# A change to a kernel

A Trainium2 kernel in raw Bass. Each change is traced through the code before it is run; then its result is given, and at the end why.

## The inputs

From the reference program:

~~~python
D_MODEL = 1024
BATCH = 1
SEQ = 256
DEPTH = 2
N_MIXERS = 2
ROPE_THETA = 500000.0
ROT_DIM = 16
Q_BLOCK = 128
NORM_EPS = 1e-6
NEG_INF = -1e30
DA_HEAD_DIM = 64
DA_V_DIM = 2 * DA_HEAD_DIM
DA_HEADS = D_MODEL // DA_V_DIM
NSA_HEAD_DIM = 64
NSA_HEADS = D_MODEL // NSA_HEAD_DIM
NSA_KV_GROUPS = 2
NSA_HEADS_PER_GROUP = NSA_HEADS // NSA_KV_GROUPS
NSA_CMP_BLOCK = 32
NSA_CMP_STRIDE = 16
NSA_CMP_HIDDEN = 4 * NSA_HEAD_DIM
NSA_SEL_BLOCK = 64
NSA_TOP_N = 16
NSA_WINDOW = 512
NSA_FORCE = 1e4
NSA_IN_DIM = NSA_HEADS * NSA_HEAD_DIM + 6 * NSA_KV_GROUPS * NSA_HEAD_DIM + 3 * NSA_HEADS
MOE_GROUPS = 4
MOE_EXPERTS_PER_GROUP = 8
MOE_EXPERTS = MOE_GROUPS * MOE_EXPERTS_PER_GROUP
MOE_TOP_K = 2
MOE_HIDDEN = D_MODEL // 4
GRID_W = 64
ROPE_THETA_2 = 10000.0
EPS = 1e-6
PLE_DIM = 256
MLA_HEADS = 8
MLA_Q_LORA = 256
MLA_KV_LORA = 128
MLA_NOPE = 64
MLA_ROPE = 32
MLA_V = 64
GLA_HEADS = 4
GLA_DK = 64
GLA_DV = 128
GLA_GATE_RANK = 16
GLA_GATE_NORM = 16.0
GLA_CHUNK = 64
def setup_inputs(seed=0):
    out = dict(first_inputs(seed))
    for name, value in second_inputs(seed + 1).items():
        if name != "x":
            out[name + "_2"] = value
    return out
def setup_inputs(seed=0):
    import zlib
    import numpy as np
    out = dict(_drawn_inputs(seed))
    spreads = {}
    factors = {'diff_lambda': 6.576,
     'diff_subln_g': 3.99,
     'nsa_cmp_pos': 8.0,
     'nsa_cmp_b1': 8.0,
     'moe_b_group': 8.0,
     'moe_b_expert': 6.658,
     'mla_q_norm_2': 8.0,
     'mla_kv_norm_2': 8.0,
     'gla_gate_w_fwd_2': 4.258,
     'gla_gate_b_fwd_2': 8.0,
     'gla_gate_w_bwd_2': 4.289,
     'gla_gate_b_bwd_2': 8.0,
     'gla_norm_2': 8.0,
     'gqa_q_norm_2': 8.0,
     'gqa_k_norm_2': 8.0,
     'ple_gate_b_2': 8.0}
    for name, (base, spread) in spreads.items():
        noise = np.random.default_rng([zlib.crc32(name.encode()), seed]).standard_normal(out[name].shape)
        drawn = base * np.exp(spread * noise) if base else spread * noise
        out[name] = __import__('jax').numpy.asarray(drawn.astype(out[name].dtype))
    for name, factor in factors.items():
        out[name] = (out[name] * factor).astype(out[name].dtype)
    return out
~~~

## The kernel

This version passes the check below. Parts that the changes do not touch are left out, as marked.

~~~python
import itertools
import math
from contextlib import ExitStack
import numpy as np
import concourse.bass as bass
from concourse import mybir
F32 = mybir.dt.float32
BF16 = mybir.dt.bfloat16
I32 = mybir.dt.int32
U32 = mybir.dt.uint32
ALU = mybir.AluOpType
ACT = mybir.ActivationFunctionType
AX = mybir.AxisListType.X
P = 128
T = 256
TT = T // P
D = 1024
C = D // P
EPS = 1e-6
NEG = 1e30
# ... lines 21 to 25 left out
NSA_Q = 1024
NCMP = T // 16 - 1
# ... lines 28 to 39 left out
def _layout():
    at = 0
    for name, n in (("ident", P), ("ones", P), ("mean", P), ("ones64", P), ("rot16", P), ("rot64", P), ("rot_mla", P),
                    ("before", P), ("tri_f", P), ("tri_b", P), ("iota", P), ("slots", 3 * P),
                    ("slot_col", E1_GROUPS), ("spill", E1), ("first", E1), ("bump", E1), ("limits", T // BLK), ("pair", E1_GROUPS // 2),
                    ("cos_m", T), ("sin_m", T), ("cos_g", T), ("sin_g", T),
                    ("fold", 2 * NCMP), ("cmp_ok", TT * NCMP), ("cmp_bd", 2), ("inv_freq", 1)):
        CONST[name] = (at, n)
        at += n
    return at
N_CONST = _layout()
N_PARAMS, N_LATE = 21, 20
ADA_FIRST = 2
ADA_STEP = {"diff": (0, 1, 2, 3, 4, 5), "nsa": (1, 5, 9, 13)}
ADA_X = {"diff": 0, "nsa": 6}
def shape_constants():
    c = np.zeros((P, N_CONST), np.float32)
    def put(name, a):
        at, n = CONST[name]
        c[:a.shape[0], at:at + n] = a
    def rotation(size, base, half, parts):
# ... lines 61 to 114 left out
def program(nc, A, out):
    ctx = ExitStack()
    with ctx:
        sems = {}
        def S(name):
            if name not in sems:
                sems[name] = ctx.enter_context(nc.semaphore(name))
            return sems[name]
        def sb(name, shape, dt=F32):
            return ctx.enter_context(nc.sbuf_tensor(name, shape, dt))
        ps = ctx.enter_context(nc.psum_tensor("ps", [P, 8, 512], F32))
# ... lines 126 to 128 left out
        hT = sb("hT", [P, C, T])
        qT = sb("qT", [P, C, T])
# ... lines 131 to 133 left out
        yT = sb("yT", [P, C, T])
        sqb = sb("sqb", [P, 1024])
# ... lines 136 to 152 left out
        gates = sb("gates", [P, TT, 48])
        rt = sb("rt", [P, 1100])
# ... lines 155 to 165 left out
        def K(name, parts=P):
            at, n = CONST[name]
            return cst[0:parts, at:at + n]
# ... lines 169 to 202 left out
        jobs = []
# ... lines 204 to 212 left out
        def job(W, k, cols, mm, evac, new=True, last=True, need=None, eng="act"):
            if new:
                n_slot[0] += 1
            jobs.append(dict(W=W, k=k, cols=cols, mm=mm, evac=evac, new=new, last=last,
                             slot=n_slot[0] - 1, need=need, eng=eng, n=len(jobs)))
            return len(jobs) - 1
        def mm_T(src, k, pieces):
            def f(w, bank):
                return [[(ps[r0:r0 + m, bank, o0:o0 + T], w[:, kk, c0:c0 + m], src[:, kk, :]) for kk in range(k)]
                        for c0, m, r0, o0 in pieces]
            return f
        def mm_V(src, k, cols, c0=0, n=None):
            n = n or cols
            def f(w, bank):
                return [[(ps[:, bank, tt * n:(tt + 1) * n], src[:, kk, tt * P:(tt + 1) * P], w[:, kk, c0:c0 + n])
                         for kk in range(k)] for tt in range(TT)]
            return f
        def copy_to(*pairs, func=ACT.Copy):
            def f(bank):
                for src, dst in pairs:
                    last = nc.scalar.activation(dst, src(bank), func)
                return last
            return f
        def whole(bank):
            return ps[:, bank, :]
        def pair_dst(buf, s):
            return buf[:, 2 * s:2 * s + 2, :].rearrange("p c t -> p (c t)")
        def dense(W, src, dst, n, need):
            return [job(W[:, 256 * s:256 * s + 256], 8, 256,
                        mm_T(src, 8, [(0, P, 0, 0), (P, P, 0, T)]),
                        copy_to((whole, pair_dst(dst, s))), need=need) for s in range(n)]
        ropes = []
        ph = {}
# ... lines 246 to 252 left out
        def out_jobs(W, need):
            return [job(W[:, 256 * s:256 * s + 256], 8, 256, mm_T(oT, 8, [(0, P, 0, 0), (P, P, 0, T)]),
                        s, need=need, eng="dve") for s in range(4)]
        for _ in ADA_STEP["diff"]:
            ada_reserve()
        ph["diff_out"] = len(jobs)
        out_jobs(A["diff_w_out"][0], "attention")
        slot_moe = {0: n_slot[0]}
# ... lines 261 to 267 stand in the diff
        def twice(dst):
# ... lines 269 to 275 stand in the diff
                                       mm_T(hT, 8, [(0, P, 0, 0)]),
                                       copy_to((lambda b: ps[:, b, 0:T], vTb[which])))
        for t in range(2):
# ... lines 279 to 295 stand in the diff
                    return [[(ps[32 * (j % 4):32 * (j % 4) + 32, bank, 0:256], blk[:, t, 8 * half + j, :], w[:, j, :],
# ... lines 297 to 302 stand in the diff
            return gk
        job(A["nsa_cmp_w2"][0, 0], 2, 64, f,
            copy_to((lambda b: ps[0:64, b, 0:2 * NCMP].rearrange("p (g n) -> p g n", g=2), kcmp[0:64, :, 0, :]),
                    (lambda b: ps[64:P, b, 0:2 * NCMP].rearrange("p (g n) -> p g n", g=2), kcmp[64:P, :, 1, :])),
            need=("gelu", 1))
        def f(w, bank):
            return [[(ps[:, bank, 64 * g:64 * g + 64],
                      gh8[:, m, g, :, :].rearrange("p o n -> p (o n)"),
                      w[:, m, 0:64]) for m in range(2)] for g in range(2)]
# ... lines 312 to 318 stand in the diff
        out_jobs(A["nsa_w_out"][0], "attention")
        slot_moe[1] = n_slot[0]
        n_slot[0] += 12 * E1_GROUPS
        ph["even"] = len(jobs)
        ew = A["w_in_even_2"][0]
        scr = yT[:, :, :].rearrange("p c t -> p (c t)")
# ... lines 325 to 361 left out
        for tt in range(TT):
# ... lines 363 to 416 left out
        span = {a: range(ph[a], ph[b]) for a, b in zip(phases, phases[1:])}
        acts_before, res_no, part_no = {}, {}, {}
# ... lines 419 to 422 left out
        acts_before[len(jobs)] = sum(x["eng"] == "act" for x in jobs)
# ... lines 424 to 435 left out
        def await_need(eng, need):
            name, value = evacuated(need[1]) if need[0] == "job" else need
            eng.wait_ge(S(name), value)
        cd, sd = cosd[:, 0, :], cosd[:, 1, :]
        for s in range(8):
# ... lines 441 to 451 stand in the diff
            ropes.append((pair_dst(qT, s), 2, 0, 96, K("rot_mla"), K("cos_m"), K("sin_m"), ("job", ev_uq + s)))
        r_odd = len(ropes)
        def odd_pair(s):
            return (kT, s) if s < 2 else (qT, s - 2)
        for s in range(6):
            ropes.append((pair_dst(*odd_pair(s)), 2, 0, P, K("rot64"), K("cos_g"), K("sin_g"),
# ... lines 458 to 482 left out
        def pn_columns(i, c, tt):
            first = next(b for b in pn_batch if i in b)[0] if i < 8 else 8
# ... lines 485 to 495 left out
        PC = vt[:, 512:1024].rearrange("p (a h n) -> p a h n", a=TT, h=16)
# ... lines 497 to 499 left out
        def step(kind, pairs, rows, first=True, last=True, out=None, scale=64 ** -0.5, coef=None, cmp=None):
# ... lines 501 to 518 left out
        st_span = {k: [x for x in steps if x["kind"] == k] for k in ("diff", "nsa", "mla", "gqa")}
        o_after, outs = {}, 0
        for k, xs in st_span.items():
            for x in xs:
                x["outs"] = outs
                outs += x["last"]
            o_after[k] = outs
# ... lines 526 to 537 stand in the diff
                    users.append(("ada_evac", 1 + a + 1))
        soft = {k: [flat(hT)[:, 1024 * x:1024 * x + 1024] for x in range(2)] for k in ("diff", "nsa", "gqa")}
        soft["mla"] = [vt[:, 1024:2048], hfl[:, 0:1024]]
        def p_of(x):
# ... lines 542 to 559 left out
        def rtv(first, n, parts=P, **kw):
# ... lines 561 to 688 left out
        def _(pe):
# ... lines 690 to 692 left out
            def tr(dst, src, k=P):
                return nc.tensor.transpose(dst, src, ident[0:k, 0:k])
            def project(js):
                for j in js:
                    jb = jobs[j]
                    chunked = jb["need"] and jb["need"][0] == "h_ready"
                    if isinstance(jb["need"], tuple) and not chunked:
                        pe.wait_ge(S(jb["need"][0]), jb["need"][1])
                    if jb["new"]:
                        slot_in(jb["slot"])
                    if j >= 2:
                        await_need(pe, ("job", j - 2))
                    for x, grp in enumerate(jb["mm"](slot_view(jb["slot"], jb["k"], jb["cols"]), j % 2)):
                        for i, (o, l, r, *flags) in enumerate(grp):
                            if chunked and x == 0:
                                pe.wait_ge(S("h_ready"), C * (jb["need"][1] - 1) + i + 1)
                            start, stop = flags or (i == 0, i == len(grp) - 1)
                            last = mmul(o, l, r, start=start, stop=stop)
                    last.then_inc(S(finished(j)[0]), 1)
                    after(j)
            rope_next = [0]
            def rope(i):
                buf, n, r0, rows, rot, _, _, need = ropes[i]
                await_need(pe, need)
                if i >= 2:
                    pe.wait_ge(S("rope_done"), i - 1)
# ... lines 719 to 727 left out
            def ropes_until(end):
                while rope_next[0] < end:
                    rope(rope_next[0])
                    rope_next[0] += 1
# ... lines 732 to 771 left out
            def norm(n, out=None, fill=()):
                first = square_sum if n < 5 else mean_sum
# ... lines 774 to 797 left out
            def o_bank(user):
                if user >= 2:
                    pe.wait_ge(S(users[user - 2][0]), users[user - 2][1])
                return user % 2
# ... lines 802 to 810 left out
            def attention(name):
# ... lines 812 to 847 left out
                def values(x):
# ... lines 849 to 853 left out
                    if x["causal"]:
# ... lines 855 to 860 left out
                        if x["cmp"] is not None:
# ... lines 862 to 866 left out
                            last = mmul(ps[:, b, 0:T], vbd[rr, g, :, :].rearrange("p e d -> p (e d)"), PcT[rr, g, :],
                                        start=False, stop=True, skip_group_check=True)
                    else:
                        for i in range(2):
                            for u, r in enumerate(x["rows"]):
# ... lines 872 to 877 stand in the diff
                for i, x in enumerate(xs):
# ... lines 879 to 894 stand in the diff
            def to_tokens(src, count):
                for tt in range(TT):
                    for c in range(C):
                        last = tr(ps[:, tok_bank(tt) + c // 4, P * (c % 4):P * (c % 4) + P], src[:, c, P * tt:P * tt + P])
# ... lines 899 to 904 left out
            def router(m, src, n):
# ... lines 906 to 911 left out
                for k in range(C):
                    pe.wait_ge(S("h_ready"), C * (2 * m + 1) + k + 1)
# ... lines 914 to 955 left out
            def experts1(m):
# ... lines 957 to 1009 left out
                for g in range(E1_GROUPS):
                    gate_up(g)
                    if g == 0:
                        pe.wait_ge(S("Lw_ready"), m + 1)
                        for a in range(4):
                            for tt in range(TT):
                                o0 = T * (a % 2) + P * tt
# ... lines 1017 to 1028 left out
            def experts2(m, part):
                first, groups, ff = E2_PARTS[part][0], len(E2_PARTS[part]), E2_FF
# ... lines 1031 to 1041 left out
                await_need(pe, ("job", before[-1]))
# ... lines 1043 to 1094 left out
            def gla_gates():
                pe.wait_ge(S("proj_evac"), acts_before[ev_lr] + 1)
# ... lines 1097 to 1125 left out
            def gla_updates():
                await_need(pe, ("job", ev_gv[1]))
# ... lines 1128 to 1138 left out
            def gla_outputs():
                pe.wait_ge(S("st_ready"), 2)
                for c, tt in itertools.product(range(2), range(TT)):
                    o0, heads = T * c + P * tt, (2 * c, 2 * c + 1)
# ... lines 1143 to 1190 left out
            pe.wait_ge(S("o_evac"), o_after["diff"])
# ... lines 1192 to 1195 left out
            norm(1, "diff_out")
            pe.wait_ge(S("late_params"), 16 * N_LATE)
            route1(0)
# ... lines 1199 to 1225 stand in the diff
            ada_columns(range(6, 10), (2, 3))
            norm(3, "nsa_out")
            route1(1)
# ... lines 1229 to 1231 left out
            project([ev_lr, ev_gq])
# ... lines 1233 to 1278 left out
            pe.wait_ge(S("h_ready"), 9 * C)
            to_tokens(xT, 4)
        @block.scalar
        def _(act):
            func = nc.scalar.activation
            chain = [0]
            def link(ins):
                chain[0] += 1
                ins.then_inc(S("act_chain"), 1)
                act.wait_ge(S("act_chain"), chain[0])
            def ada_row(x):
                act.wait_ge(S("slot_used"), ada_slot(ADA_FIRST + x, 3) + 1)
                func(ada_rows[x], ps[:, o_user["ada", x] % 2, 0:T], ACT.Copy).then_inc(S("ada_evac"), 1)
            def evacuate(js):
                for j in js:
                    if jobs[j]["eng"] == "act":
                        act.wait_ge(S(finished(j)[0]), finished(j)[1])
                        jobs[j]["evac"](j % 2).then_inc(S("proj_evac"), 1)
            def roots(n, fill=()):
                for a in range(4):
                    name, value = ("xc_ready", 4 * (n - 5) + a + 1) if n >= 5 else x_pair(n, a)
                    act.wait_ge(S(name), value)
                    func(sq[:, 512 * a:512 * a + 512], pair_dst(xT, a), ACT.Square).then_inc(S("sq_ready"), 1)
                evacuate(fill[0:1])
                act.wait_ge(S("sq_mm"), n + 1)
                func(st[:, :], ps[:, 2, 0:T], ACT.Sqrt, bias=eps_col, scale=1.0 / D).then_inc(S("std_ready"), 1)
                evacuate(fill[1:2])
            def gain(n):
# ... lines 1307 to 1309 left out
                for c in range(C):
# ... lines 1311 to 1318 left out
                    else:
                        l, which = (n - 5) // 2, "ln1" if n % 2 else "ln2"
                        last = func(dst[:, c, :], dst[:, c, :], ACT.Identity, scale=col(which + "_g_2", 8 * l + c),
                                    bias=col(which + "_b_2", 8 * l + c))
                    last.then_inc(S("h_ready"), 1)
# ... lines 1324 to 1326 left out
            def pn_square(i):
                srcs, need = pns[i][0], pns[i][4]
                await_need(act, need)
# ... lines 1330 to 1347 left out
            def attention(name):
                xs = st_span[name]
                ada = ADA_STEP.get(name, ())
                def exps(x):
                    n, p, b = x["n"], p_of(x), 2 + 2 * (x["n"] % 2)
                    act.wait_ge(S("nm_ready"), n + 1)
                    if n >= 2:
                        act.wait_ge(S("t_done"), n - 1)
                    for tt, cols in enumerate([slice(0, P), slice(P, P + T)] if x["causal"] else
                                              [slice(0, T), slice(T, 2 * T)]):
                        for u in range(2):
                            a = 2 * tt + u
                            last = func(p[:, u, cols], ps[:, b + u, cols], ACT.Exp, bias=stat(x, "bias")[:, a:a + 1],
                                        scale=x["scale"], accum_out=stat(x, "sum")[:, a:a + 1])
                    last.then_inc(S("exp_done"), 1)
                def move(x):
                    n, pt = x["n"], pt_of(x)
                    act.wait_ge(S("t_done"), n + 1)
                    if n >= 2:
                        act.wait_ge(S("v_done"), n - 1)
                    if x["kind"] == "diff":
                        last = func(pt[:, 0, 0:384], ps[:, 6 + n % 2, 0:384], ACT.Copy)
                    elif x["causal"]:
                        last = func(pt[:, :, 0:384], ps[:, 6:8, 0:384], ACT.Copy)
                    else:
                        last = func(pt, ps[:, 6:8, :], ACT.Copy)
                    last.then_inc(S("pt_ready"), 1)
                def after(i):
                    if i in ada:
                        ada_row(ADA_X[name] + ada.index(i))
# ... lines 1378 to 1383 stand in the diff
                    if i >= 1:
                        move(xs[i - 1])
                    if i >= 2:
                        after(i - 2)
                move(xs[-1])
                after(len(xs) - 2)
                after(len(xs) - 1)
# ... lines 1391 to 1397 left out
            def route1(m):
# ... lines 1399 to 1405 left out
                func(rt_c[:, 6:8], rt_c[:, 4:6], ACT.Exp).then_inc(S("e1_ready"), 1)
# ... lines 1407 to 1419 left out
            def experts1(m):
# ... lines 1421 to 1428 left out
                for g in range(E1_GROUPS):
                    act.wait_ge(S("slot_used"), n0 + 12 * g + 4)
                    func(sg[:, 0:ff], ps[:, 0, 0:ff], ACT.Silu).then_inc(S("e1_sg"), 1)
                    if g == 0:
                        act.wait_ge(S("lr_mm"), m + 1)
                        func(sqb[:, :], psf(2, 2), ACT.Copy).then_inc(S("lr_ready"), 1)
# ... lines 1435 to 1439 left out
            def experts2(m, part):
                first, groups, ff = E2_PARTS[part][0], len(E2_PARTS[part]), E2_FF
# ... lines 1442 to 1463 left out
            def gla_decays():
                for d in range(2):
                    act.wait_ge(S("cum_mm"), d + 1)
                    func(gE[d][0], ps[:, 6 + d, :], ACT.Exp, scale=1.0 / 16.0)
                    func(gE[d][1], ps[:, 6 + d, :], ACT.Exp, scale=-1.0 / 16.0).then_inc(S("e_ready"), 1)
                for d in range(2):
                    act.wait_ge(S("diff_ready"), d + 1)
                    func(gE[d][2], gE[d][2], ACT.Exp, scale=1.0 / 16.0).then_inc(S("el_ready"), 1)
# ... lines 1472 to 1496 left out
            for a in range(4):
                func(pair_dst(xT, a), ps[:, a, :], ACT.Copy).then_inc(S("x_turned"), 1)
# ... lines 1499 to 1504 left out
            func(misc[0:1, 4:6], misc[0:1, 2:4], ACT.Exp).then_inc(S("lam_exp"), 1)
# ... lines 1506 to 1512 left out
            evacuate(span["diff"][:4])
            act.wait_ge(S("p_mm"), 1)
            func(pTall[:, :, :, :].rearrange("p l k t -> p (l k t)"), psf(5, 2), ACT.Copy).then_inc(S("pT_ready"), 1)
            evacuate(span["diff"][4:])
            attention("diff")
            partition_norms(0)
            norm(1)
# ... lines 1520 to 1526 stand in the diff
                func(gh[:, m, :], ps[:, 6, 32 * m:32 * m + 30], ACT.Gelu_apprx_tanh, bias=col("nsa_cmp_b1", m))
            for m in range(2):
                for g in range(2):
                    src = ps[:, 6, 64 + 32 * m + NCMP * g:64 + 32 * m + NCMP * g + NCMP]
                    last = func(gh8[:, m, g, :, 0:NCMP],
# ... lines 1532 to 1544 stand in the diff
            experts1(1)
            norm(4)
            evacuate([ev_lr, ev_gq])
            gla_gates()
            evacuate([ev_gk, ev_gv[0]])
            gla_decays()
            evacuate([ev_gv[1], ev_cq])
# ... lines 1552 to 1586 left out
        def _(dve):
            V = nc.vector
            chain = [0]
            def link(ins):
                chain[0] += 1
                ins.then_inc(S("dve_chain"), 1)
                dve.wait_ge(S("dve_chain"), chain[0])
            def scale(n):
                def pairs(dst, by, op):
# ... lines 1596 to 1606 left out
            def norm(n):
                scale(n)
                dve.wait_ge(S("h_ready"), C * (n + 1))
            rope_at = [0]
            def ropes_until(end):
                while rope_at[0] < end:
                    i = rope_at[0]
                    buf, n, r0, rows, _, cos, sin, _ = ropes[i]
                    rr = slice(r0, r0 + rows)
                    b3 = buf[rr, :].rearrange("p (c t) -> p c t", c=n)
                    t3 = rtmp[rr, 0:n * T].rearrange("p (c t) -> p c t", c=n)
                    p3 = ps[rr, 2 + i % 2, 0:n * T].rearrange("p (c t) -> p c t", c=n)
                    cb = cos[rr, :].rearrange("p (o t) -> p o t", o=1).to_broadcast([rows, n, T])
                    sb_ = sin[rr, :].rearrange("p (o t) -> p o t", o=1).to_broadcast([rows, n, T])
                    dve.wait_ge(S("rope_mm"), i + 1)
                    V.tensor_tensor(t3, p3, sb_, ALU.mult)
                    link(V.tensor_tensor(b3, b3, cb, ALU.mult))
                    V.tensor_tensor(b3, b3, t3, ALU.add).then_inc(S("rope_done"), 1)
                    dve.wait_ge(S("rope_done"), i + 1)
                    rope_at[0] += 1
            def pn_inverse(b):
                dve.wait_ge(S("pn_std"), b + 1)
                r = pn[:, pn_range(pn_batch[b])]
                V.reciprocal(r, r).then_inc(S("pn_inv"), 1)
            def partition_norm(i):
                srcs, _, _, apply, _ = pns[i]
                n = srcs[0].shape[-1]
                if i in (6, 7):
                    await_need(dve, ("job", ev_gr[i - 6]))
# ... lines 1636 to 1640 left out
                        last = V.tensor_tensor(dst, dst, times, ALU.mult)
                last.then_inc(S("pn_done"), 1)
                dve.wait_ge(S("pn_done"), i + 1)
            def partition_norms(b):
# ... lines 1645 to 1651 stand in the diff
                    dve.wait_ge(S("s_done"), n + 1)
                    if x["causal"]:
                        V.tensor_reduce(m[:, 0:2], ps[:, b:b + 2, 0:P], AX, ALU.max)
                        link(V.tensor_reduce(m[:, 2:4], ps[:, b:b + 2, P:P + T], AX, ALU.max))
                    else:
                        link(V.tensor_reduce(m.rearrange("p (t u) -> p u t", t=TT),
                                             ps[:, b:b + 2, :].rearrange("p u (t n) -> p u t n", t=TT), AX, ALU.max))
                    V.tensor_scalar(stat(x, "bias"), m, -x["scale"], None, ALU.mult).then_inc(S("nm_ready"), 1)
                def normalise(x):
# ... lines 1661 to 1671 left out
                    else:
# ... lines 1673 to 1675 left out
                        for tt, cols in enumerate((slice(0, P), slice(P, P + T)) if x["causal"] else
                                                  (slice(0, T), slice(T, 2 * T))):
                            w = cols.stop - cols.start
                            rb = r[:, 2 * tt:2 * tt + 2].rearrange("p (u o) -> p u o", o=1).to_broadcast([P, 2, w])
                            last = V.tensor_tensor(p[:, :, cols], p[:, :, cols], rb, ALU.mult)
                    last.then_inc(S("p_ready"), 1)
                def outputs(x):
                    if x["last"]:
                        dve.wait_ge(S("v_done"), x["n"] + 1)
# ... lines 1685 to 1694 stand in the diff
                    outputs(x)
                dve.wait_ge(S("o_evac"), o_after[name])
            def residual(name, gate=None):
                for j in span[name]:
                    s, r = jobs[j]["evac"], res_no[j]
# ... lines 1700 to 1710 left out
            def route1(m):
# ... lines 1712 to 1738 left out
                V.tensor_tensor(rt_c[:, 4:6], rt_m8[:, :, 1], rt_m8[:, :, 0], ALU.subtract).then_inc(S("v10_ready"), 1)
# ... lines 1740 to 1745 left out
                V.tensor_tensor(for_sel, rt_oh[:, 0, :, :], rt_oh[:, 1, :, :], ALU.add).then_inc(S("sel_ready"), 1)
# ... lines 1747 to 1754 left out
                link(V.tensor_tensor(rt_at, rt_rank, K("first").rearrange("p (o n) -> p o n", o=1)
                                     .to_broadcast([P, TT, E1]), ALU.add))
# ... lines 1757 to 1788 left out
            def route2(m):
                V.memset(yT[:, :, :], 0.0).then_inc(S("y_added"), 1)
# ... lines 1791 to 1820 left out
            def combine1(g):
                at = K("slot_col")[:, g:g + 1]
                link(V.scalar_tensor_tensor(rtmp[:, :], rows_of[:, 0, :], at, rows_of[:, 1, :], ALU.is_equal, ALU.mult))
                V.tensor_tensor(Cgb[:, g % 2, :], rtmp[:, 0:T], rtmp[:, T:2 * T], ALU.add).then_inc(S("e1_C"), 1)
# ... lines 1825 to 1858 left out
            def experts2(m, part):
                first, groups, ff = E2_PARTS[part][0], len(E2_PARTS[part]), E2_FF
# ... lines 1861 to 1864 left out
                with dve.Fori(0, groups) as i:
# ... lines 1866 to 1882 left out
                    V.tensor_tensor(yT[:, :, :].rearrange("p c t -> p (c t)"), yT[:, :, :].rearrange("p c t -> p (c t)"),
                                    psf(0, 4), ALU.add).then_inc(S("y_added"), 1)
# ... lines 1885 to 1887 left out
            def embedding(m, part):
                for a in GATE_PARTS[part]:
                    dve.wait_ge(S("proj_evac"), acts_before[ph[f"gate{m - 2}"] + a] + 1)
# ... lines 1891 to 1898 left out
            def gla_stage():
                for d in range(2):
                    dve.wait_ge(S("ln_ready"), d + 1)
                    V.scalar_tensor_tensor(la[d].rearrange("p a n -> p (a n)"), psf(4 + d), 0.0, lnb[d],
                                           ALU.min, ALU.subtract).then_inc(S("la_ready"), 1)
                for d in range(2):
# ... lines 1905 to 1912 left out
                    await_need(dve, ("job", ev_gk))
# ... lines 1914 to 1970 left out
            V.tensor_scalar(trib[:, :], K("before"), -NEG, None, ALU.mult)
# ... lines 1972 to 1992 left out
            V.tensor_reduce(misc[0:1, 2:4], pr, AX, ALU.add).then_inc(S("lam_sum"), 1)
            dve.wait_ge(S("lam_exp"), 1)
            link(V.tensor_tensor(misc[0:1, 8:9], misc[0:1, 5:6], misc[0:1, 4:5], ALU.subtract))
            V.tensor_scalar(misc[0:1, 8:9], misc[0:1, 8:9], -LAMBDA_INIT, None, ALU.add).then_inc(S("lam_ready"), 1)
# ... lines 1997 to 2006 left out
            dve.wait_ge(S("h_ready"), C)
            ropes_until(r_nsa)
            dve.wait_ge(S("proj_evac"), acts_before[ph["diff_out"]])
# ... lines 2010 to 2016 left out
            V.memset(misc[:, 55:56], 0.0).then_inc(S("gain_ready"), 1)
            residual("diff_out", gate=0)
            norm(1)
# ... lines 2020 to 2026 stand in the diff
            V.memset(kcmp, 0.0).then_inc(S("kcmp_zero"), 1)
            dve.wait_ge(S("proj_evac"), acts_before[nsa_src["c1"]] + 1)
            for t in range(2):
                for g in range(2):
                    kc = kcp[t][:, g, :]
                    win = bass.AP(kc.tensor, kc.offset, [list(kc.ap[0]), [1, 16], [8, NCMP]])
                    last = V.tensor_tensor(blk[:, t, :, NCMP * g:NCMP * g + NCMP], win,
# ... lines 2034 to 2071 stand in the diff
            norm(3)
            route1(1)
            experts1(1)
            norm(4)
# ... lines 2076 to 2078 left out
            dve.wait_ge(S("proj_evac"), acts_before[ph["even_out"]])
# ... lines 2080 to 2096 left out
            dve.wait_ge(S("proj_evac"), acts_before[ph["odd_out"]])
# ... lines 2098 to 2131 left out
~~~

## The check

Each version is built for the chip and then run in the instruction-level simulator with its race detector on. The run must end, and the outputs must be finite and agree with the reference within bounds. A version can fail by a data race, a semaphore race, a deadlock, NaN or inf, wrong values, a read of memory that it has not written, or a refusal by the build. The simulator fills memory that was never written with NaN and refuses most reads of bytes that still belong to an earlier tile.

## Change 1, to the kernel above

~~~diff
--- before.py
+++ after.py
@@ -261,7 +261,6 @@
         n_slot[0] += 12 * E1_GROUPS
         ph["nsa"] = len(jobs)
         nw = A["nsa_w_in"][0]
-        dense(nw, hT, qT, 4, ("h_ready", 3))
         kdup = {"s": kT[:, 0:2, :], "w": kT[:, 2:4, :]}
         vTb = {"s": kT[:, 4, :], "w": kT[:, 5, :]}
         kcp = {0: sqb[:, 0:256].rearrange("p (g u) -> p g u", g=2), 1: sqb[:, 256:512].rearrange("p (g u) -> p g u", g=2)}
@@ -269,7 +268,14 @@
             return [(lambda b, g=g: ps[64 * g:64 * g + 64, b, 0:T], dst[64 * half:64 * half + 64, g, :])
                     for g in range(2) for half in range(2)]
         nsa_src = {}
-        for which, off in (("s", 256), ("w", 512)):
+        yfl = yT[:, :, :].rearrange("p c t -> p (c t)")
+        blk = yfl[:, 0:1024].rearrange("p (t j n) -> p t j n", t=2, j=16)
+        hpart = yfl[:, 1024:2048].rearrange("p (t a n) -> p t a n", t=2, a=2)
+        gh = sqb[:, 512:572].rearrange("p (m n) -> p m n", m=2)
+        gh8 = rt[:, 512:1024].rearrange("p (m g o n) -> p m g o n", m=2, g=2, o=8)
+        kcmp = sqb[:, 640:640 + 4 * NCMP].rearrange("p (g e n) -> p g e n", g=2, e=2)
+        vbd = sqb[:, 704:960].rearrange("p (g e d) -> p g e d", g=2, e=2)
+        def nsa_kv(which, off):
             nsa_src["k" + which] = job(nw[:, NSA_Q + off:NSA_Q + off + 128], 8, 128,
                                        mm_T(hT, 8, [(0, P, 0, 0)]), copy_to(*twice(kdup[which])))
             nsa_src["v" + which] = job(nw[:, NSA_Q + off + 128:NSA_Q + off + 256], 8, 128,
@@ -279,17 +285,10 @@
             pairs = [(lambda b, g=g, e=e: ps[64 * g:64 * g + 64, b, 0:T].rearrange("p (u e) -> p u e", e=2)[:, :, e],
                       kcp[t][64 * e:64 * e + 64, g, :]) for g in range(2) for e in range(2)]
             nsa_src["c" + str(t)] = job(nw[:, NSA_Q + 128 * t:NSA_Q + 128 * t + 128], 8, 128,
-                                        mm_T(hT, 8, [(0, P, 0, 0)]), copy_to(*pairs))
-        nsa_src["gate"] = job(nw[:, NSA_Q + 768:NSA_Q + 816], 8, 48, mm_V(hT, 8, 48),
-                              copy_to((lambda b: ps[:, b, 0:96].rearrange("p (a n) -> p a n", a=TT), gates[:, :, :]),
-                                      func=ACT.Sigmoid))
-        yfl = yT[:, :, :].rearrange("p c t -> p (c t)")
-        blk = yfl[:, 0:1024].rearrange("p (t j n) -> p t j n", t=2, j=16)
-        hpart = yfl[:, 1024:2048].rearrange("p (t a n) -> p t a n", t=2, a=2)
-        gh = sqb[:, 512:572].rearrange("p (m n) -> p m n", m=2)
-        gh8 = rt[:, 512:1024].rearrange("p (m g o n) -> p m g o n", m=2, g=2, o=8)
-        kcmp = sqb[:, 640:640 + 4 * NCMP].rearrange("p (g e n) -> p g e n", g=2, e=2)
-        vbd = sqb[:, 704:960].rearrange("p (g e d) -> p g e d", g=2, e=2)
+                                        mm_T(hT, 8, [(0, P, 0, 0)]), copy_to(*pairs),
+                                         need=("h_ready", 3) if t == 0 else None)
+        nsa_kv("s", 256)
+        nsa_w1 = len(jobs)
         for t in range(2):
             for half in range(2):
                 def f(w, bank, t=t, half=half):
@@ -297,6 +296,10 @@
                               j < 4, j >= 4) for j in range(8)]]
                 job(A["nsa_cmp_w1"][0, t, 1024 * half:1024 * half + 1024, :], 8, 256, f,
                     copy_to((lambda b: ps[:, b, 0:256], hpart[:, t, half, :])), need=("blk_ready", 1))
+        nsa_kv("w", 512)
+        nsa_src["gate"] = job(nw[:, NSA_Q + 768:NSA_Q + 816], 8, 48, mm_V(hT, 8, 48),
+                              copy_to((lambda b: ps[:, b, 0:96].rearrange("p (a n) -> p a n", a=TT), gates[:, :, :]),
+                                      func=ACT.Sigmoid))
         def f(w, bank):
             gk = [[(ps[64 * half:64 * half + 64, bank, 0:30], w[:, m, 0:64], gh[:, m, :]) for m in range(2)]
                   for half in range(2)]
@@ -312,7 +315,8 @@
         nsa_src["cmp"] = job(A["nsa_cmp_w2"][0, 1], 2, 64, f,
                              copy_to(*[(lambda b, g=g: ps[:, b, 64 * g:64 * g + 64], vbd[:, g, e, :])
                                        for g in range(2) for e in range(2)]))
-        nsa_w2 = len(jobs) - 2
+        nsa_q = len(jobs)
+        dense(nw, hT, qT, 4, None)
         for _ in ADA_STEP["nsa"]:
             ada_reserve()
         ph["nsa_out"] = len(jobs)
@@ -441,11 +445,12 @@
             buf = qT if s < 4 else kT
             ropes.append((pair_dst(buf, s % 4), 2, 0, P, K("rot16"), cd, sd, ("job", span["diff"][s])))
         r_nsa = len(ropes)
-        for s in range(4):
-            ropes.append((pair_dst(qT, s), 2, 0, P, K("rot16"), cd, sd, ("job", span["nsa"][s])))
         for i, w in enumerate("sw"):
             ropes.append((pair_dst(kT, i), 2, 0, P, K("rot16"), cd, sd, ("job", nsa_src["k" + w])))
             ropes.append((kT[:, 4 + i, :], 1, 0, P, K("rot16"), cd, sd, ("job", nsa_src["v" + w])))
+        r_nsa_q = len(ropes)
+        for s in range(4):
+            ropes.append((pair_dst(qT, s), 2, 0, P, K("rot16"), cd, sd, ("job", nsa_q + s)))
         r_even = len(ropes)
         ropes.append((kpe, 1, 64, 32, K("rot_mla"), K("cos_m"), K("sin_m"), ("job", ev_kpe)))
         for s in range(4):
@@ -526,12 +531,12 @@
         o_user, users = {}, []
         for k, xs in st_span.items():
             for i, x in enumerate(xs):
-                if k == "nsa" and i == 0:
+                if k == "nsa" and i == 1:
                     o_user["pc"] = len(users)
                     users.append(("pct_ready", 1))
                 if x["first"]:
                     users.append(("o_evac", x["outs"] + 1))
-                o_user[x["n"]] = len(users) - 1
+                o_user[x["n"]] = len(users) - 1 if x["first"] else o_user[x["n"] - 1]
                 if x["last"] and (at := i) in ADA_STEP.get(k, ()):
                     a = ADA_X[k] + ADA_STEP[k].index(at)
                     o_user["ada", a] = len(users)
@@ -872,6 +877,15 @@
                                 last = mmul(ps[r, b, 0:T], x["pairs"][u][2][i], pt[:, u, T * i:T * i + T],
                                             start=i == 0, stop=i == 1, skip_group_check=True)
                     last.then_inc(S("v_done"), 1)
+                def compressed_turned(i):
+                    if name == "nsa" and i == 1:
+                        pe.wait_ge(S("pc_ready"), 1)
+                        b = o_bank(o_user["pc"])
+                        for g in range(2):
+                            for tt in range(TT):
+                                last = tr(ps[:, b, T * g + P * tt:T * g + P * tt + P],
+                                          PC[:, tt, 8 * g:8 * g + 8, :].rearrange("p h n -> p (h n)"))
+                        last.then_inc(S("pct_mm"), 1)
                 pe.wait_ge(S("att_go"), {"diff": 1, "nsa": 2, "mla": 3, "gqa": 4}[name])
                 scores(xs[0])
                 scores(xs[1])
@@ -879,16 +893,9 @@
                     if i + 2 < len(xs):
                         scores(xs[i + 2])
                     transposes(x)
-                    if name == "nsa" and i == 0:
-                        pe.wait_ge(S("pc_ready"), 1)
-                        b = o_bank(o_user["pc"])
-                        for g in range(2):
-                            for tt in range(TT):
-                                last = tr(ps[:, b, T * g + P * tt:T * g + P * tt + P],
-                                          PC[:, tt, 8 * g:8 * g + 8, :].rearrange("p h n -> p (h n)"))
-                        last.then_inc(S("pct_mm"), 1)
                     if i >= 1:
                         values(xs[i - 1])
+                        compressed_turned(i)
                         if i - 1 in ada:
                             ada_other(ADA_X[name] + ada.index(i - 1))
                 values(xs[-1])
@@ -1199,27 +1206,31 @@
             experts1(0)
             norm(2)
             rope_limit[0] = r_even
-            project(range(ph["nsa"], nsa_w2))
-            pe.wait_ge(S("proj_evac"), acts_before[nsa_w2])
+            project(range(ph["nsa"], nsa_src["vw"]))
+            await_need(pe, ("job", nsa_w1 + 3))
             for t in range(2):
                 for m in range(2):
                     for half in range(2):
                         last = mmul(ps[:, 6, 32 * (2 * t + m):32 * (2 * t + m) + 30], hpart[:, t, half, P * m:P * m + P],
                                     K("fold"), start=(half == 0), stop=(half == 1))
             last.then_inc(S("hsum_mm"), 1)
-            project(range(nsa_w2, ph["nsa_out"]))
-            ropes_until(r_even)
-            pe.wait_ge(S("rope_done"), r_even)
+            project(range(nsa_src["vw"], nsa_q + 2))
+            pe.wait_ge(S("rope_done"), r_nsa_q)
             for i in range(2):
                 for tt in range(TT):
                     last = tr(ps[:, 7, 256 * i + P * tt:256 * i + P * tt + P], kT[:, 4 + i, P * tt:P * tt + P])
             last.then_inc(S("vt_mm"), 1)
-            pe.wait_ge(S("proj_evac"), acts_before[nsa_src["cmp"]] + 1)
-            for tt in range(TT):
-                for c in range(C):
-                    o0 = 2 * NCMP * (C * tt + c)
-                    last = mmul(ps[:, 4, o0:o0 + 2 * NCMP], qT[:, c, P * tt:P * tt + P],
-                                kcmp[:, c // 4, :, :].rearrange("p e n -> p (e n)"), start=True, stop=True)
+            project(range(nsa_q + 2, nsa_q + 4))
+            await_need(pe, ("job", nsa_src["cmp"]))
+            for s in range(4):
+                if s == 2:
+                    ropes_until(r_even)
+                pe.wait_ge(S("rope_done"), r_nsa_q + s + 1)
+                for c in (2 * s, 2 * s + 1):
+                    for tt in range(TT):
+                        o0 = 2 * NCMP * (C * tt + c)
+                        last = mmul(ps[:, 6, o0:o0 + 2 * NCMP], qT[:, c, P * tt:P * tt + P],
+                                    kcmp[:, c // 4, :, :].rearrange("p e n -> p (e n)"), start=True, stop=True)
             last.then_inc(S("sc_mm"), 1)
             attention("nsa")
             pe.wait_ge(S("o_evac"), o_after["nsa"])
@@ -1378,6 +1389,11 @@
                 for i, x in enumerate(xs):
                     exps(x)
                     if name == "nsa" and i == 1:
+                        act.wait_ge(S("sc_sub"), 1)
+                        for tt in range(TT):
+                            last = func(PC[:, tt, :, 0:NCMP], PC[:, tt, :, 0:NCMP], ACT.Exp, scale=0.125)
+                        last.then_inc(S("sc_exp"), 1)
+                    if name == "nsa" and i == 2:
                         act.wait_ge(S("pct_mm"), 1)
                         func(PcT.rearrange("p g t -> p (g t)"), ps[:, o_user["pc"] % 2, :], ACT.Copy)\
                             .then_inc(S("pct_ready"), 1)
@@ -1520,7 +1536,7 @@
             route1(0)
             experts1(0)
             norm(2)
-            evacuate(range(ph["nsa"], nsa_w2))
+            evacuate(range(ph["nsa"], nsa_src["vw"]))
             act.wait_ge(S("hsum_mm"), 1)
             act.wait_ge(S("kcmp_zero"), 1)
             for m in range(2):
@@ -1532,13 +1548,10 @@
                                 src.rearrange("p (o n) -> p o n", o=1).to_broadcast([P, 8, NCMP]),
                                 ACT.Gelu_apprx_tanh, bias=col("nsa_cmp_b1", 2 + m))
             last.then_inc(S("gelu"), 1)
-            evacuate(range(nsa_w2, ph["nsa_out"]))
+            evacuate(range(nsa_src["vw"], nsa_q + 2))
             act.wait_ge(S("vt_mm"), 1)
             func(vt[:, 0:512], ps[:, 7, :], ACT.Copy).then_inc(S("vt_ready"), 1)
-            act.wait_ge(S("sc_sub"), 1)
-            for tt in range(TT):
-                last = func(PC[:, tt, :, 0:NCMP], PC[:, tt, :, 0:NCMP], ACT.Exp, scale=0.125)
-            last.then_inc(S("sc_exp"), 1)
+            evacuate(range(nsa_q + 2, nsa_q + 4))
             attention("nsa")
             norm(3)
             route1(1)
@@ -1645,7 +1658,7 @@
                 pn_inverse(b)
                 for i in pn_batch[b]:
                     partition_norm(i)
-            def attention(name):
+            def attention(name, early=None, later=None):
                 xs = st_span[name]
                 def neg_max(x):
                     n, b, m = x["n"], 2 + 2 * (x["n"] % 2), stat(x, "max")
@@ -1685,10 +1698,14 @@
                         V.tensor_copy(x["out"], ps[:, o_user[x["n"]] % 2, 0:T]).then_inc(S("o_evac"), 1)
                 neg_max(xs[0])
                 neg_max(xs[1])
+                if early:
+                    early()
                 for i, x in enumerate(xs):
                     normalise(x)
                     if i + 2 < len(xs):
                         neg_max(xs[i + 2])
+                    if later and i == 0:
+                        later()
                     if i >= 2:
                         outputs(xs[i - 2])
                 for x in xs[-2:]:
@@ -2020,7 +2037,6 @@
             route1(0)
             experts1(0)
             norm(2)
-            ropes_until(r_even)
             V.memset(blk[:, :, :, 2 * NCMP:32], 0.0)
             V.memset(rt[:, 512:1024], 0.0)
             V.memset(PC[:, :, :, NCMP:16], 0.0)
@@ -2034,38 +2050,42 @@
                                            colsA[:, 2, 16 * t:16 * t + 16].rearrange("p (j o) -> p j o", o=1)
                                            .to_broadcast([P, 16, NCMP]), ALU.add)
             last.then_inc(S("blk_ready"), 1)
-            link(V.tensor_scalar(rt[:, 400:430], K("cmp_ok"), NEG, -NEG, ALU.mult, ALU.add))
-            dve.wait_ge(S("sc_mm"), 1)
-            neg = rt[:, 400:430].rearrange("p (a o n) -> p a o n", a=TT, o=1)
-            okb = K("cmp_ok").rearrange("p (a o n) -> p a o n", a=TT, o=1)
-            PCn = PC[:, :, :, 0:NCMP]
-            for tt in range(TT):
-                s = ps[:, 4, 16 * NCMP * tt:16 * NCMP * (tt + 1)].rearrange("p (h n) -> p h n", h=16)
-                last = V.tensor_tensor(PCn[:, tt, :, :], s, neg[:, tt].to_broadcast([P, 16, NCMP]), ALU.add)
-            link(last)
-            PCf = PCn.rearrange("p a h n -> p (a h) n")
-            link(V.tensor_reduce(rt[:, 440:472], PCf, AX, ALU.max))
-            V.tensor_tensor(PCf, PCf, rt[:, 440:472].rearrange("p (h o) -> p h o", o=1).to_broadcast([P, 32, NCMP]),
-                            ALU.subtract).then_inc(S("sc_sub"), 1)
+            ropes_until(r_nsa_q)
             dve.wait_ge(S("proj_evac"), acts_before[nsa_src["cmp"]] + 1)
             bd = K("cmp_bd").rearrange("p (e o) -> p e o", o=1).to_broadcast([P, 2, 64])
             for g in range(2):
                 last = V.tensor_tensor(vbd[:, g, :, :], vbd[:, g, :, :], bd, ALU.mult)
             last.then_inc(S("vbd_ready"), 1)
+            link(V.tensor_scalar(rt[:, 400:430], K("cmp_ok"), NEG, -NEG, ALU.mult, ALU.add))
+            ropes_until(r_even)
             dve.wait_ge(S("vt_ready"), 1)
             V.memset(misc[:, 58:59], 0.0).then_inc(S("att_go"), 1)
-            dve.wait_ge(S("sc_exp"), 1)
-            for tt in range(TT):
-                last = V.tensor_tensor(PCn[:, tt, :, :], PCn[:, tt, :, :], okb[:, tt].to_broadcast([P, 16, NCMP]), ALU.mult)
-            link(last)
-            link(V.tensor_reduce(rt[:, 440:472], PCf, AX, ALU.add))
-            link(V.tensor_scalar(rt[:, 440:472], rt[:, 440:472], 1e-30, None, ALU.max))
-            link(V.reciprocal(rt[:, 480:512], rt[:, 440:472]))
-            link(V.tensor_tensor(rt[:, 480:512].rearrange("p (a h) -> p a h", a=TT),
-                                 rt[:, 480:512].rearrange("p (a h) -> p a h", a=TT), gates[:, :, 0:48:3], ALU.mult))
-            V.tensor_tensor(PCf, PCf, rt[:, 480:512].rearrange("p (h o) -> p h o", o=1)
-                            .to_broadcast([P, 32, NCMP]), ALU.mult).then_inc(S("pc_ready"), 1)
-            attention("nsa")
+            PCn = PC[:, :, :, 0:NCMP]
+            PCf = PCn.rearrange("p a h n -> p (a h) n")
+            neg = rt[:, 400:430].rearrange("p (a o n) -> p a o n", a=TT, o=1)
+            okb = K("cmp_ok").rearrange("p (a o n) -> p a o n", a=TT, o=1)
+            def compressed_logits():
+                dve.wait_ge(S("sc_mm"), 1)
+                for tt in range(TT):
+                    s = ps[:, 6, 16 * NCMP * tt:16 * NCMP * (tt + 1)].rearrange("p (h n) -> p h n", h=16)
+                    last = V.tensor_tensor(PCn[:, tt, :, :], s, neg[:, tt].to_broadcast([P, 16, NCMP]), ALU.add)
+                link(last)
+                link(V.tensor_reduce(rt[:, 440:472], PCf, AX, ALU.max))
+                V.tensor_tensor(PCf, PCf, rt[:, 440:472].rearrange("p (h o) -> p h o", o=1).to_broadcast([P, 32, NCMP]),
+                                ALU.subtract).then_inc(S("sc_sub"), 1)
+            def compressed_weights():
+                dve.wait_ge(S("sc_exp"), 1)
+                for tt in range(TT):
+                    last = V.tensor_tensor(PCn[:, tt, :, :], PCn[:, tt, :, :], okb[:, tt].to_broadcast([P, 16, NCMP]), ALU.mult)
+                link(last)
+                link(V.tensor_reduce(rt[:, 440:472], PCf, AX, ALU.add))
+                link(V.tensor_scalar(rt[:, 440:472], rt[:, 440:472], 1e-30, None, ALU.max))
+                link(V.reciprocal(rt[:, 480:512], rt[:, 440:472]))
+                link(V.tensor_tensor(rt[:, 480:512].rearrange("p (a h) -> p a h", a=TT),
+                                     rt[:, 480:512].rearrange("p (a h) -> p a h", a=TT), gates[:, :, 0:48:3], ALU.mult))
+                V.tensor_tensor(PCf, PCf, rt[:, 480:512].rearrange("p (h o) -> p h o", o=1)
+                                .to_broadcast([P, 32, NCMP]), ALU.mult).then_inc(S("pc_ready"), 1)
+            attention("nsa", compressed_logits, compressed_weights)
             ada_vectors(1, 2, 4, psf(2, 2), 3)
             modulation(3)
             residual("nsa_out", gate=1)
~~~

### Trace

1. The hunks in order.
- Jobs: the nsa order becomes c0, c1, ks, vs, four w1 jobs, kw, vw, gate, two w2 jobs, q0 to q3. The `h_ready` need moves to c0. Views of `yT`, `sqb` and `rt` are named earlier with the same ranges.
- Ropes: ks, vs, kw, vw come first, then the four q ropes from `r_nsa_q`.
- `users` / `o_user`: the `pc` entry moves from nsa step 0 to step 1, and non-first steps inherit the previous step's user.
- PE attention: the PC transposes move from iteration 0 to iteration 1, after `values(xs[0])`.
- PE main: projection split, rope waits, and compressed scores from bank 4 to bank 6 in four slices.
- ACT: the compressed exp moves to step 1, the PcT copy to step 2, and evacuations are resplit.
- DVE: `attention` gets `early` and `later`, and the compressed softmax splits into those two callbacks.

2. Job order and `h_ready`. c0 is now first, with `need=("h_ready", 3) if t == 0`. `project` waits on `C * 2 + i + 1`, so 17 up to 24 over its eight matmuls. Later jobs read hT behind those waits in the same PE stream. The w1 jobs wait on `blk_ready`. DVE reaches that after `acts_before[nsa_src["c1"]] + 1`, and the removed `ropes_until(r_even)` no longer stands in front of it. No cycle there.

3. Is `hpart` complete at the fold? `await_need(pe, ("job", nsa_w1 + 3))` waits for the last w1 evacuation. ACT evacuates through kw before it waits on `hsum_mm`, and kw only needs its slot and job j-2. The gelu follows, then w2 through `need=("gelu", 1)`. Closed.

4. Ropes. PE waits on `rope_done >= r_nsa_q` after projecting through q1, without its own `ropes_until`. The ropes must be emitted by `after(j)`, whose body is left out. vw has five jobs after it by then. The q0 and q1 ropes must also be emitted by q3's `after`; `if s == 2: ropes_until(r_even)` covers the other two. The DVE side runs `ropes_until(r_nsa_q)`, then vbd, then `ropes_until(r_even)`, in rope order. Nothing printed contradicts this, and nothing printed closes it.

5. Bank 6 for the compressed scores. The columns end at 2*15*16 = 480, inside 512 fp32. The earlier occupant is hsum, read by the gelu. The cmp evacuation follows the gelu on ACT, and PE awaits it. DVE reads bank 6 in `compressed_logits`, and `link(last)` waits for those adds before `normalise(xs[0])` can release `p_ready`. The wait for `p_ready` in `transposes` is left out. Moving off bank 4 is needed, since scores of odd n use banks 4 and 5 and start before DVE reads the logits.

6. The softmax handshakes. DVE: `neg_max` of steps 0 and 1, logits, `sc_sub`. ACT: `exps(xs[0])`, `exps(xs[1])`, wait `sc_sub`, `sc_exp`. DVE iteration 0: `normalise(xs[0])`, `neg_max(xs[2])`, `compressed_weights`, `pc_ready`. PE iteration 1: `transposes(xs[1])`, `values(xs[0])`, then the PC transposes. `transposes(xs[1])` needs `normalise(xs[1])`, which is after `later()` on DVE and does not depend on PE. ACT at i = 2 waits on `pct_mm`, which PE supplies in iteration 1. This chain advances.

7. The user table. `ADA_STEP["nsa"]` is (1, 5, 9, 13), and entries are made only under `x["last"]`. Two rows per step and the outputs' plain `tensor_copy` fit steps in pairs: first at even i, last at odd i. The `steps` construction is left out, but the new inherit clause for a non-first step only matters under that reading. Let U be the count of users before nsa.
- Old: pc = U, xs0 = U+1, ada 6 = U+2, xs2 = U+3.
- New: xs0 and xs1 = U, pc = U+1, ada 6 = U+2, xs2 = U+3, xs4 = U+4, ada 7 = U+5.

`o_bank` waits on `users[user - 2]`. In the old table ada 6 waited on `("pct_ready", 1)`. In the new one it waits on `("o_evac", x["outs"] + 1)` of xs0, the evacuation of the first pair's output. Can that evacuation happen before PE goes past ada 6?

8. PE, traced. Before the loop: scores 0 and 1. Iteration 0: scores 2, transposes 0. Iteration 1: scores 3, transposes 1, values 0, PC transposes. Iteration 2: scores 4, transposes 2, values 1, then `if i - 1 in ada` holds with i - 1 = 1, so `ada_other(6)`. Scores 5 belongs to iteration 3, behind it.

9. DVE, traced. `outputs(xs[0])` at i = 2 does nothing, since xs0 is not last. `outputs(xs[1])` is the increment wanted. It runs at i = 3, after `normalise(xs[3])` and `neg_max(xs[5])`. `neg_max` has `dve.wait_ge(S("s_done"), n + 1)` for xs5, which needs scores 5.

So PE in iteration 2 waits for `o_evac` of xs1. DVE in iteration 3 waits for scores 5. Scores 5 sits after PE's wait. That is a cycle.

10. Could another path break it? `outputs` is called only at i - 2 and for the last two steps. The body of `ada_other` is left out. ACT reads its row from `ps[:, o_user["ada", x] % 2, 0:T]`, which is bank U % 2, the bank of xs0 and xs1. A version without `o_bank` would overwrite the undrained output, so it would not be a pass. The `users` entry `("ada_evac", ...)` shows ada takes its turn in this rotation.

11. Is the cycle only at this spot? ada 7 = U+5 waits on users[U+3], the output of steps 2 and 3. DVE copies that at i = 5 after `neg_max(xs[7])`, whose scores PE issues in iteration 5. ada 7 is in iteration 6, so it is fine. xs2 = U+3 waits on `pct_ready`, also fine. In the old table, xs2's values waited on the first pair's `o_evac` in PE iteration 3, after scores 5. Moving pc by one place put that wait one iteration too early, at ada 6 only.

12. Weighing. The cycle of steps 8 and 9 does not depend on timing: PE, an in-order stream at its waits, cannot reach scores 5. It rests on the pairing of steps and on `ada_other` using `o_bank`, both strongly implied. The unseen `after` in step 4 could only add an earlier hang. Forecast: PE stops at the first nsa ada product, DVE stops at `s_done` for step 5, and the run deadlocks.

Verdict before the run: it deadlocks (chance of passing: 6 in 100).

### Result

The version deadlocked.

~~~text
DeadlockException: Deadlock detected!
simulate(): machine quiescent with 18 timeline(s) still parked — deadlock:
  core 0 I-12994: parked on SemWait { wait: SyncWait { sync_type: semaphore, id: 114, ant_name: Some("slot_used"), wait_mode: sem_ge_imm, wait_value: Some(213), wait_reg: None }, receive_overhead_ns: 8 }
  core 0 I-14435: parked on SemWait { wait: SyncWait { sync_type: semaphore, id: 137, ant_name: Some("s_done"), wait_mode: sem_ge_imm, wait_value: Some(14), wait_reg: None }, receive_overhead_ns: 7 }
[cut]
~~~

## Trying a fix

Steps 7 to 9 found it. The `s_done` wait for 14 is `neg_max(xs[5])`, with n = 13; `slot_used` 213 is likely the row's `ada_row` wait. The message is cut. Row 6 must follow the first pair's evacuation: step 3 puts its turn behind `xs[2]`.

~~~diff
--- before.py
+++ after.py
@@ -51,5 +51,5 @@
 N_PARAMS, N_LATE = 21, 20
 ADA_FIRST = 2
-ADA_STEP = {"diff": (0, 1, 2, 3, 4, 5), "nsa": (1, 5, 9, 13)}
+ADA_STEP = {"diff": (0, 1, 2, 3, 4, 5), "nsa": (3, 5, 9, 13)}
 ADA_X = {"diff": 0, "nsa": 6}
 def shape_constants():
~~~

The users become first pair U, pc U+1, second pair U+2, row 6 U+3. The second pair waits for the first evacuation in iteration 3, after scores 5; row 6 waits only for `pct_ready`. From U+4 on the places are unchanged, and row 7 waits for row 6, which ACT moves at i = 5. The risks are a left-out line that fixes the row's step, and a race or second fault that the deadlock hid. Chance of passing: 82 in 100.

The patched version passed the check.

The pass confirms that giving row 6 a turn behind the second pair breaks the cycle; the patched version was not run on a chip. It cures the fault and gives up row 6's place after step 1. Calling `outputs(xs[i - 2])` before `neg_max(xs[i + 2])` on DVE is another place, untested. "row 6 waits only for `pct_ready`" is true of `o_bank` alone: PE issues it after `values(xs[3])`. Reading `slot_used` as `ada_row` guessed at left-out lines. Taking n = 13 for `xs[5]` rests on eight diff steps, whose construction is left out, and the PE's own wait is not identified in the printed part of the message.

## Why change 1 failed

The rule comes from the code: each user of the two alternating output banks waits for the release of the user two places before it, and that release must not need work that the waiting engine issues only after its wait. Before the change `pc` at step 0 stood two places ahead of row 6, so row 6 waited on `pct_ready`. After it the first pair stood there, and DVE releases that pair only after `neg_max(xs[5])`, whose scores the PE issues after row 6. A chip would hang too, since these are ordinary semaphore waits; not run there.

The trace in hindsight. The forecast was right, and by the right cause: steps 7 to 9 decided it.

Step 6 is false in saying that `normalise(xs[1])` "does not depend on PE". `neg_max(xs[2])` precedes it on DVE and waits for scores 2. The PE issues those in iteration 0, so that step's conclusion stands.

Steps 7 and 10 rested on left-out lines, the pairing of steps and the body of `ada_other`. The pass of the patched version, changed only in `ADA_STEP`, supports both without showing those lines. Step 4 left open which ropes `after(j)` emits; reaching step 5 of nsa attention settles that no earlier hang occurs there. The trace named no second fault, and the pass shows none.

To carry over. When a user is moved in a rotation of shared banks, renumber the users after it and check, for each, that the release two places back does not need, directly or through another engine, work that the waiting engine issues only after its wait.
